# A change to a kernel

A Trainium2 kernel in Tile for eight cores. Each change is traced through the code before it is run; then its result is given, and at the end why.

## The inputs

From the reference program:

~~~python
D_MODEL = 1024
BATCH = 1
SEQ = 2048
DEPTH = 1
MIX_WIDTH = D_MODEL
GLA_WIDTH = MIX_WIDTH // 2
GLA_HEADS = 4
GLA_DV = GLA_WIDTH // GLA_HEADS
GLA_DK = GLA_DV // 2
GLA_KEY_WIDTH = GLA_HEADS * GLA_DK
GATE_RANK = 16
GATE_TAU = 16.0
CHUNK = 64
FNET_WIDTH = MIX_WIDTH - GLA_WIDTH
FNET_GROUPS = 4
FNET_GDIM = FNET_WIDTH // FNET_GROUPS
LN_EPS = 1e-5
RMS_EPS = 1e-6
DEEPNORM_ALPHA = (2.0 * DEPTH) ** 0.25
DEEPNORM_BETA = (8.0 * DEPTH) ** -0.25
_SPLITS = [GLA_KEY_WIDTH,
           GLA_KEY_WIDTH,
           GLA_WIDTH,
           GATE_RANK,
           GATE_RANK,
           GLA_WIDTH,
           FNET_WIDTH,
           FNET_WIDTH]
IN_WIDTH = sum(_SPLITS)
_OFFSETS = list(np.cumsum(_SPLITS)[:-1])
kernel_name = "hybrid_gla_fnet_deepnorm_encoder"
_drawn_inputs = setup_float32
def setup_float32(seed: int = 0) -> dict:
    key = jax.random.key(0)
    ks = jax.random.split(key, 12)
    x = jax.random.normal(ks[0], (BATCH, SEQ, D_MODEL), jnp.float32)
    w_in = jax.random.normal(ks[1], (DEPTH, D_MODEL, IN_WIDTH), jnp.float32) * D_MODEL ** -0.5
    v0, v1 = 2 * GLA_KEY_WIDTH, 2 * GLA_KEY_WIDTH + GLA_WIDTH
    w_in = w_in.at[:, :, v0:v1].multiply(DEEPNORM_BETA)
    w_gate_up_fwd = jax.random.normal(ks[2], (DEPTH, GATE_RANK, GLA_KEY_WIDTH), jnp.float32) * GATE_RANK ** -0.5
    b_gate_fwd = jax.random.normal(ks[3], (DEPTH, GLA_KEY_WIDTH), jnp.float32) * 0.1
    w_gate_up_bwd = jax.random.normal(ks[4], (DEPTH, GATE_RANK, GLA_KEY_WIDTH), jnp.float32) * GATE_RANK ** -0.5
    b_gate_bwd = jax.random.normal(ks[5], (DEPTH, GLA_KEY_WIDTH), jnp.float32) * 0.1
    gla_norm_g = 1.0 + 0.02 * jax.random.normal(ks[6], (DEPTH, GLA_WIDTH), jnp.float32)
    w_fnet = jax.random.normal(ks[7], (DEPTH, FNET_GROUPS, FNET_GDIM, FNET_GDIM), jnp.float32) * FNET_GDIM ** -0.5
    w_out = jax.random.normal(ks[8], (DEPTH, MIX_WIDTH, D_MODEL), jnp.float32) * (MIX_WIDTH ** -0.5 * DEEPNORM_BETA)
    ln_g = 1.0 + 0.02 * jax.random.normal(ks[9], (DEPTH, D_MODEL), jnp.float32)
    ln_b = 0.02 * jax.random.normal(ks[10], (DEPTH, D_MODEL), jnp.float32)
    return {"x": x, "w_in": w_in, "w_gate_up_fwd": w_gate_up_fwd, "b_gate_fwd": b_gate_fwd,
            "w_gate_up_bwd": w_gate_up_bwd, "b_gate_bwd": b_gate_bwd, "gla_norm_g": gla_norm_g,
            "w_fnet": w_fnet, "w_out": w_out, "ln_g": ln_g, "ln_b": ln_b}
def setup_float32(seed=0):
    import zlib
    import numpy as np
    out = dict(_drawn_inputs(seed))
    spreads = {}
    factors = {'w_gate_up_fwd': 4.062,
     'b_gate_fwd': 8.0,
     'w_gate_up_bwd': 3.977,
     'b_gate_bwd': 8.0,
     'gla_norm_g': 8.0,
     'ln_g': 2.85,
     'ln_b': 2.921}
    for name, (base, spread) in spreads.items():
        noise = np.random.default_rng([zlib.crc32(name.encode()), seed]).standard_normal(out[name].shape)
        drawn = base * np.exp(spread * noise) if base else spread * noise
        out[name] = __import__('jax').numpy.asarray(drawn.astype(out[name].dtype))
    for name, factor in factors.items():
        out[name] = (out[name] * factor).astype(out[name].dtype)
    return out
def setup_inputs():
    return {k: jnp.asarray(v).astype(jnp.bfloat16) for k, v in setup_float32(0).items()}
~~~

## The kernel

This version passes the check below. Lines that stand in the diff are not repeated here, as marked.

~~~python
import numpy as np
# ... lines 2 to 7 stand in the diff
ALU = mybir.AluOpType
NPBF = ml_dtypes.bfloat16
# ... lines 10 to 29 stand in the diff
        "SC": np.sin(2 * np.pi * s * t / 128),
        "O1": np.full((128, 128), 1.0 / 128),
    }
    off, o = {}, 0
    for k, v in parts.items():
        off[k] = o
        o += v.shape[1]
    return np.concatenate(list(parts.values()), 1).astype(NPBF), off
def _core_tables():
# ... lines 39 to 53 stand in the diff
    x, w_in, w_out = ins["x"], ins["w_in"], ins["w_out"]
    out = outs[0]
    cst_np, co = _shared_consts()
    ctab_np = _core_tables()
    cst_d = nc.inline_tensor(cst_np, name="cst_tab")
    ctab_d = nc.inline_tensor(ctab_np, name="core_tab")
    pid = nc.sync.partition_id()
    NCST = cst_np.shape[1]
    NTAB = ctab_np.shape[2]
    with tc.sbuf_pool(name="sb", bufs=1) as sb, tc.psum_pool(name="pp", bufs=8) as pp:
        def ps(shape, dtype=F32):
# ... lines 65 to 93 stand in the diff
        nc.gpsimd.dma_start(out=w2[32:33, 0:256], in_=ins["b_gate_fwd"][0:1, :])
# ... lines 95 to 108 stand in the diff
        eps_l = T([128, 1], F32, name="eps_l")
# ... lines 110 to 153 stand in the diff
            p = ps([128, 512])
            mm(p[:], lhsT=gT[:, t * 128:(t + 1) * 128], rhs=w2[:], start=True, stop=True)
            y = sb.tile([128, 512], F32, name="gy", tag="f512", bufs=4)
            nc.vector.tensor_scalar(y[:], p[:], -40.0, None, op0=ALU.max)
            nc.scalar.activation(y[:], y[:], AF.Exp, scale=-1.0)
            nc.scalar.activation(y[:], y[:], AF.Ln, bias=1.0)
# ... lines 160 to 340 stand in the diff
            mm(pm[:].rearrange("p a i -> p (a i)"), lhsT=C("O1"), rhs=o2[:], start=True, stop=True)
            rr = sb.tile([128, 2, 256], F32, name="rr", tag="f512", bufs=4)
            nc.scalar.activation(rr[:], pm[:], AF.Ln, bias=eps_r[:])
            nc.scalar.activation(rr[:], rr[:], AF.Exp, scale=-0.5)
# ... lines 345 to 397 stand in the diff
~~~

## The check

Each version is built for the chip and then run in the instruction-level simulator with its race detector on. The run must end, and the outputs must be finite and agree with the reference within bounds. A version can fail by a data race, a semaphore race, a deadlock, NaN or inf, wrong values, a read of memory that it has not written, or a refusal by the build. The simulator fills memory that was never written with NaN and refuses most reads of bytes that still belong to an earlier tile. Tile gives a tile its slot at its first write; tiles of one tag take their slots in the order in which the code first writes them, while other ready work may be reordered; a deadlock over slots is found when the kernel is built. The race detector takes semaphore waits and drains, with what follows from them, as order. Queue order serves between TensorE's matmuls and transposes, except in the row-tile case below; on another engine it does not order a compute instruction's write after an earlier compute instruction's read, whatever the distance. It also counts as data races, when nothing orders them, two engines on one PSUM bank and 32-partition quadrant, reads included; two matmuls from different row tiles of one tiling mode into one bank and quadrant; and two Pool instructions in which different Q7 cores both read or both write the same 16 partitions, the cores being counted from each operand's start partition. A wait on an engine's compute instruction covers its earlier compute instructions. Most reads of SBUF or PSUM bytes last written under another tensor's name are refused, padding included.

## Change 1, to the kernel above

~~~diff
--- before.py
+++ after.py
@@ -2,6 +2,7 @@
 import ml_dtypes
 import concourse.bass as bass
 from concourse import mybir
+from concourse.replica_groups import get_cc_xor_peer_info
 BF = mybir.dt.bfloat16
 F32 = mybir.dt.float32
 AF = mybir.ActivationFunctionType
@@ -10,20 +11,20 @@
 S, D = 2048, 1024
 GROUPS = [list(range(8))]
 ALPHA = 2.0 ** 0.25
+KN = 129
 def input_shard_spec():
     return {}
 def _shared_consts():
     r = np.arange(128)
     i_ = np.eye(128)
-    j_ = i_[::-1]
     s, t = r[:, None], r[None, :]
     f = -1.0 / 16.0
     parts = {
-        "A": np.concatenate([i_, i_], 1),
-        "B": np.concatenate([j_, -j_], 1),
+        "I": i_,
+        "J": i_[::-1],
+        "ON": np.full((128, 128), f),
         "TF": np.concatenate([(s <= t) * 1.0 - (s <= 63), (s <= t) * 1.0, (s > t) * 1.0], 1) * f,
         "TB": np.concatenate([(s >= t) * 1.0 - (s >= 64), (s >= t) * 1.0, (s < t) * 1.0], 1) * f,
-        "ON": np.full((128, 128), f),
         "MF": (s < t) * 1.0 + 2.0 * (s == t),
         "MB": (s > t) * 1.0,
         "CC": np.cos(2 * np.pi * s * t / 128),
@@ -39,15 +40,14 @@
     n = np.arange(1024) + 0.5
     tabs = []
     for c in range(8):
-        k = np.arange(256) + 256 * c
+        k = np.arange(KN) + 128 * c
         th = 2 * np.pi * n[:, None] * k[None, :] / S
-        cs = np.cos(th).reshape(8, 128, 256).transpose(1, 0, 2).reshape(128, 2048)
-        sn = np.sin(th).reshape(8, 128, 256).transpose(1, 0, 2).reshape(128, 2048)
-        al = 0.5 * np.cos(np.pi * k / S)[None].repeat(128, 0)
-        be = 0.5 * np.sin(np.pi * k / S)[None].repeat(128, 0)
-        cp = np.arange(8)
-        cm = np.stack([cp < c, cp < c, cp > c, cp > c], 1).reshape(1, 32).repeat(128, 0)
-        tabs.append(np.concatenate([al, be, cm, cs, sn], 1))
+        cs = np.cos(th).reshape(8, 128, KN).transpose(1, 0, 2)
+        sn = np.sin(th).reshape(8, 128, KN).transpose(1, 0, 2)
+        ko = np.concatenate([k[0:128], k[128:0:-1]])
+        al = np.cos(np.pi * ko / S)[None].repeat(128, 0)
+        be = np.sin(np.pi * ko / S)[None].repeat(128, 0)
+        tabs.append(np.concatenate([cs.reshape(128, -1), sn.reshape(128, -1), al, be], 1))
     return np.stack(tabs).astype(NPBF)
 def kernel(tc, ins, outs):
     nc = tc.nc
@@ -65,29 +65,26 @@
             return pp.tile(shape, dtype, tag="ps", name="ps")
         def T(shape, dtype=BF, name=None):
             return sb.tile(shape, dtype, name=name)
+        nc.scalar.preload_act_table_set("natural_log_exp_and_others")
         cst = T([128, NCST], name="cst")
-        xa = T([128, D], name="xa")
-        xb = T([128, D], name="xb")
-        xo = T([128, 2, D], name="xo")
+        xab = T([128, 2, D], name="xab")
+        wvg = T([128, 8, 544], name="wvg")
         wbig = sb.tile([128, 4, 8, 512], BF, name="wbig", tag="big")
-        wu, wqk, wv, wzf = (wbig[:, i] for i in range(4))
-        wgz = T([128, 8, 544], name="wgz")
+        wqk, wu, wzg, wzf = (wbig[:, i] for i in range(4))
         wo = T([128, 8, D], name="wo")
         w2 = T([33, 512], name="w2")
         wf = T([128, 512], name="wf")
-        tab = T([128, 544], name="tab")
-        dft = T([128, 4096], name="dft")
+        tab = T([128, NTAB], name="tab")
         lng = T([128, D], name="lng")
         lnb = T([128, D], name="lnb")
         gg = T([128, 4], name="gg")
-        def win(c0, c1):
-            return w_in[0, :, c0:c1].rearrange("(a p) c -> p a c", p=128)
-        nc.sync.dma_start(out=xa[:], in_=x[0, bass.ds(pid * 128, 128), :])
-        nc.sync.dma_start(out=xb[:], in_=x[0, bass.ds(pid * (-128) + 1920, 128), :])
+        def win(c0, c1, a0=0, a1=8):
+            return w_in[0, a0 * 128:a1 * 128, c0:c1].rearrange("(a p) c -> p a c", p=128)
         nc.scalar.dma_start(out=cst[:], in_=cst_d[:, :])
-        nc.sync.dma_start(out=wu, in_=win(1568, 2080))
-        nc.sync.dma_start(out=xo[:], in_=x[0, bass.ds(pid * 256, 256), :].rearrange("(t p) d -> p t d", p=128))
-        nc.scalar.dma_start(out=wgz[:], in_=win(1024, 1568))
+        nc.sync.dma_start(out=xab[:, 0, :], in_=x[0, bass.ds(pid * 128, 128), :])
+        nc.sync.dma_start(out=xab[:, 1, :], in_=x[0, bass.ds(pid * (-128) + 1920, 128), :])
+        nc.sync.dma_start(out=wvg[:, 0:4], in_=win(512, 1056, 0, 4))
+        nc.sync.dma_start(out=wvg[:, 4:8], in_=win(512, 1056, 4, 8))
         nc.gpsimd.memset(w2[:], 0.0)
         nc.gpsimd.dma_start(out=w2[0:16, 0:256], in_=ins["w_gate_up_fwd"][0, :, :])
         nc.gpsimd.dma_start(out=w2[16:32, 256:512], in_=ins["w_gate_up_bwd"][0, :, :])
@@ -95,14 +92,14 @@
         nc.gpsimd.dma_start(out=w2[32:33, 256:512], in_=ins["b_gate_bwd"][0:1, :])
         nc.gpsimd.dma_start(out=gg[:], in_=ins["gla_norm_g"][0, :].rearrange("(h p) -> p h", p=128))
         nc.sync.dma_start(out=wqk, in_=win(0, 512))
-        nc.scalar.dma_start(out=wv, in_=win(512, 1024))
-        nc.gpsimd.dma_start(out=wf[:].rearrange("p (g d) -> p g d", g=4), in_=ins["w_fnet"][0].rearrange("g c d -> c g d"))
-        nc.sync.dma_start(out=tab[:], in_=ctab_d[bass.ds(pid, 1), :, 0:544].rearrange("o p f -> p (o f)"))
-        nc.sync.dma_start(out=dft[:], in_=ctab_d[bass.ds(pid, 1), :, 544:NTAB].rearrange("o p f -> p (o f)"))
-        nc.scalar.dma_start(out=wzf, in_=win(2080, 2592))
+        nc.sync.dma_start(out=wu, in_=win(1568, 2080))
+        nc.sync.dma_start(out=wzg, in_=win(1056, 1568))
+        nc.sync.dma_start(out=wzf, in_=win(2080, 2592))
+        nc.sync.dma_start(out=wf[:].rearrange("p (g d) -> p g d", g=4), in_=ins["w_fnet"][0].rearrange("g c d -> c g d"))
+        nc.sync.dma_start(out=tab[:], in_=ctab_d[bass.ds(pid, 1), :, :].rearrange("o p f -> p (o f)"))
         nc.sync.dma_start(out=wo[:], in_=w_out[0].rearrange("(a p) d -> p a d", p=128))
-        nc.gpsimd.dma_start(out=lng[:], in_=ins["ln_g"][0, :].partition_broadcast(128))
-        nc.gpsimd.dma_start(out=lnb[:], in_=ins["ln_b"][0, :].partition_broadcast(128))
+        nc.sync.dma_start(out=lng[:], in_=ins["ln_g"][0, :].partition_broadcast(128))
+        nc.sync.dma_start(out=lnb[:], in_=ins["ln_b"][0, :].partition_broadcast(128))
         def C(name, lo=0, n=128):
             return cst[:, co[name] + lo: co[name] + lo + n]
         eps_r = T([128, 1], F32, name="eps_r")
@@ -110,44 +107,22 @@
         nc.vector.memset(eps_r[:], 1e-6)
         nc.vector.memset(eps_l[:], 1e-5)
         mm = nc.tensor.matmul
-        xeo = T([128, 8, 256], name="xeo")
-        for i in range(4):
-            p = ps([128, 2, 256])
-            for j in range(2):
-                d = 2 * i + j
-                mm(p[:, j, :], lhsT=xa[:, d * 128:(d + 1) * 128], rhs=C("A", 0, 256), start=True, stop=False)
-                mm(p[:, j, :], lhsT=xb[:, d * 128:(d + 1) * 128], rhs=C("B", 0, 256), start=False, stop=True)
-            if i % 2 == 0:
-                nc.vector.tensor_copy(xeo[:, 2 * i:2 * i + 2, :], p[:])
-            else:
-                nc.scalar.copy(xeo[:, 2 * i:2 * i + 2, :], p[:])
-        umine = T([128, 1024], name="umine")
-        for e in range(2):
-            p = ps([128, 512])
-            for d in range(8):
-                mm(p[:], lhsT=xeo[:, d, e * 128:(e + 1) * 128], rhs=wu[:, d, :], start=d == 0, stop=d == 7)
-            if e == 0:
-                nc.vector.tensor_copy(umine[:, 0:512], p[:])
-            else:
-                nc.scalar.copy(umine[:, 512:1024], p[:])
-        uall = T([128, 8, 1024], name="uall")
-        with tc.collective(replica_groups=GROUPS, shared_outs=[uall[:]], sems=1) as cc:
-            inc = cc.remote_dma_broadcast_einops(uall[:], umine[:], remote_sem=cc.sems[0], repeat="R p f -> S p R f")
-            cc.wait_inc(cc.sems[0], inc, acquire=[uall[:]])
         xT = T([128, 8, 256], name="xT")
         for t in range(2):
             p = ps([128, 8, 128], BF)
             for d in range(8):
-                nc.tensor.transpose(p[:, d, :], xo[:, t, d * 128:(d + 1) * 128], C("A"))
+                nc.tensor.transpose(p[:, d, :], xab[:, t, d * 128:(d + 1) * 128], C("I"))
             if t == 0:
                 nc.vector.tensor_copy(xT[:, :, 0:128], p[:])
             else:
                 nc.scalar.copy(xT[:, :, 128:256], p[:])
+        xTr = T([128, 8, 128], name="xTr")
+        nc.gpsimd.tensor_copy(xTr[:], xT[:, :, 255:127:-1])
         gT = T([33, 256], name="gT")
         nc.gpsimd.memset(gT[32:33, :], 1.0)
         p = ps([32, 256])
         for d in range(8):
-            mm(p[:], lhsT=wgz[:, d, 0:32], rhs=xT[:, d, :], start=d == 0, stop=d == 7)
+            mm(p[:], lhsT=wvg[:, d, 512:544], rhs=xT[:, d, :], start=d == 0, stop=d == 7)
         nc.vector.tensor_copy(gT[0:32, :], p[:])
         L = []
         for t in range(2):
@@ -160,181 +135,185 @@
             l = T([128, 512], name=f"L{t}")
             nc.vector.scalar_tensor_tensor(l[:], p[:], -1.0, y[:], op0=ALU.mult, op1=ALU.max)
             L.append(l)
-        qT = T([128, 2, 2, 128], name="qT")
-        kT = T([128, 2, 2, 128], name="kT")
+        v = []
+        for t in range(2):
+            p = ps([128, 512])
+            for d in range(8):
+                mm(p[:], lhsT=xT[:, d, t * 128:(t + 1) * 128], rhs=wvg[:, d, 0:512], start=d == 0, stop=d == 7)
+            vt = T([128, 512], name=f"v{t}")
+            nc.scalar.copy(vt[:], p[:])
+            v.append(vt)
         def projT(w, c0):
             p = ps([128, 2, 256])
             for j in range(2):
                 for d in range(8):
                     mm(p[:, j, :], lhsT=w[:, d, c0 + j * 128:c0 + (j + 1) * 128], rhs=xT[:, d, :], start=d == 0, stop=d == 7)
             return p
+        qT = T([128, 2, 2, 128], name="qT")
+        kT = T([128, 2, 2, 128], name="kT")
         p = projT(wqk, 256)
         nc.vector.tensor_copy(kT[:].rearrange("p a t i -> p a (t i)"), p[:])
-        p = projT(wqk, 0)
-        nc.vector.tensor_scalar(qT[:].rearrange("p a t i -> p a (t i)"), p[:], 0.125, None, op0=ALU.mult)
-        v = []
-        for t in range(2):
-            p = ps([128, 512])
-            for d in range(8):
-                mm(p[:], lhsT=xT[:, d, t * 128:(t + 1) * 128], rhs=wv[:, d, :], start=d == 0, stop=d == 7)
-            vt = T([128, 512], name=f"v{t}")
-            nc.scalar.copy(vt[:], p[:])
-            v.append(vt)
         pk = ps([128, 2, 2, 128], BF)
         for t in range(2):
             for a in range(2):
-                nc.tensor.transpose(pk[:, t, a, :], kT[:, a, t, :], C("A"))
-        kd = []
-        for t in range(2):
-            p = ps([128, 512])
-            mm(p[:, 0:256], lhsT=C("TF", 256), rhs=L[t][:, 0:256], start=True, stop=t == 1)
-            if t == 0:
-                mm(p[:, 0:256], lhsT=C("ON"), rhs=L[1][:, 0:256], start=False, stop=True)
-            mm(p[:, 256:512], lhsT=C("TB", 256), rhs=L[t][:, 256:512], start=True, stop=t == 0)
-            if t == 1:
-                mm(p[:, 256:512], lhsT=C("ON"), rhs=L[0][:, 256:512], start=False, stop=True)
-            en = sb.tile([128, 2, 256], BF, name="en", tag="en", bufs=2)
-            nc.scalar.activation(en[:].rearrange("p a b -> p (a b)"), p[:], AF.Exp)
-            kt = T([128, 2, 256], name=f"kd{t}")
-            for a in range(2):
-                nc.vector.tensor_tensor(kt[:, a, :], pk[:, t].rearrange("p a i -> p (a i)"), en[:, a, :], op=ALU.mult)
-            kd.append(kt)
-        kvmine = T([128, 520], name="kvmine")
-        pt = ps([128, 4])
+                nc.tensor.transpose(pk[:, t, a, :], kT[:, a, t, :], C("I"))
+        send = T([128, 8, 2, 66], name="send")
+        pt = ps([128, 4, 2])
         for dr in range(2):
             for a in range(2):
                 for t in range(2):
-                    mm(pt[:, dr * 2 + a:dr * 2 + a + 1], lhsT=L[t][:, dr * 256 + a * 128:dr * 256 + (a + 1) * 128],
-                       rhs=C("ON", 0, 1), start=t == 0, stop=t == 1)
-        nc.vector.tensor_copy(kvmine[:, 512:516], pt[:])
-        nc.vector.tensor_tensor(kvmine[:, 516:520], pt[:], kvmine[:, 512:516], op=ALU.subtract)
-        p = ps([128, 4, 128])
+                    s = t if dr == 0 else 1 - t
+                    mm(pt[:, dr * 2 + a, s:s + 1], lhsT=L[t][:, dr * 256 + a * 128:dr * 256 + (a + 1) * 128],
+                       rhs=C("ON", 0, 1), start=True, stop=True)
+        dec = T([128, 4, 2], F32, name="dec")
+        nc.scalar.activation(dec[:], pt[:], AF.Exp)
+        s5 = send[:].rearrange("p (e h) s f -> p e h s f", h=2)
+        for vh in range(2):
+            nc.vector.tensor_copy(s5[:, :, vh, :, 64], dec[:])
+            nc.vector.tensor_tensor(s5[:, :, vh, :, 65], dec[:], s5[:, :, vh, :, 64], op=ALU.subtract)
+        for t in range(2):
+            p = ps([128, 512])
+            mm(p[:, 0:256], lhsT=C("TF", 256), rhs=L[t][:, 0:256], start=True, stop=True)
+            mm(p[:, 256:512], lhsT=C("TB", 256), rhs=L[t][:, 256:512], start=True, stop=True)
+            en = sb.tile([128, 2, 256], BF, name="en", tag="en", bufs=2)
+            nc.scalar.activation(en[:].rearrange("p a b -> p (a b)"), p[:], AF.Exp)
+            kd = sb.tile([128, 2, 256], BF, name="kd", tag="kd", bufs=2)
+            nc.vector.tensor_tensor(kd[:], pk[:, t].rearrange("p a i -> p (a i)").unsqueeze(1).broadcast_to([128, 2, 256]), en[:], op=ALU.mult)
+            p = ps([128, 2, 4, 64])
+            for dr in range(2):
+                for h in range(4):
+                    r0 = 64 * (h % 2)
+                    mm(p[r0:r0 + 64, dr, 2 * (h // 2):2 * (h // 2) + 2, :].rearrange("p a f -> p (a f)"), lhsT=kd[:, dr, h * 64:(h + 1) * 64],
+                       rhs=v[t][:, h * 128:(h + 1) * 128], start=True, stop=True)
+            nc.vector.tensor_copy(send[:, 0:4, t, 0:64], p[:, 0])
+            nc.scalar.copy(send[:, 4:8, 1 - t, 0:64], p[:, 1])
+        recv = T([128, 8, 2, 66], name="recv")
+        with tc.collective(replica_groups=GROUPS, shared_outs=[recv[:]], sems=1) as cc:
+            inc = cc.remote_dma_broadcast_einops(recv[:].rearrange("p r s f -> p r (s f)"), send[:].rearrange("p r s f -> p r (s f)"),
+                                                 remote_sem=cc.sems[0], rearrange="R P S F -> S P R F")
+            cc.wait_inc(cc.sems[0], inc, acquire=[recv[:]])
+        pA = ps([128, 512])
+        for d in range(8):
+            mm(pA[:], lhsT=xT[:, d, 0:128], rhs=wu[:, d, :], start=d == 0, stop=d == 7)
+        ua = T([128, 512], F32, name="ua")
+        nc.scalar.copy(ua[:], pA[:])
+        pB = ps([128, 512])
+        for d in range(8):
+            mm(pB[:], lhsT=xTr[:, d, :], rhs=wu[:, d, :], start=d == 0, stop=d == 7)
+        umine = T([128, 1024], name="umine")
+        nc.vector.tensor_tensor(umine[:, 0:512], ua[:], pB[:], op=ALU.add)
+        nc.vector.tensor_tensor(umine[:, 512:1024], ua[:], pB[:], op=ALU.subtract)
+        uall = T([128, 8, 1024], name="uall")
+        with tc.collective(replica_groups=GROUPS, shared_outs=[uall[:]], sems=1) as cc:
+            inc = cc.remote_dma_broadcast_einops(uall[:], umine[:], remote_sem=cc.sems[0], repeat="R p f -> S p R f")
+            cc.wait_inc(cc.sems[0], inc, acquire=[uall[:]])
+        dsum = T([128, 8, 2], F32, name="dsum")
+        nc.vector.tensor_tensor(dsum[:], recv[:, :, :, 64], recv[:, :, :, 65], op=ALU.add)
+        st = T([128, 16, 64], F32, name="st")
+        back = T([128, 8, 2, 64], name="back")
+        nc.vector.memset(st[:, 0, :], 0.0)
+        order = [(r, 0) for r in range(8)] + [(r, 1) for r in range(7, -1, -1)]
+        for i in range(15):
+            r, s = order[i]
+            nc.vector.scalar_tensor_tensor(st[:, i + 1, :], st[:, i, :], dsum[:, r, s:s + 1], recv[:, r, s, 0:64], op0=ALU.mult, op1=ALU.add)
+            if i == 6:
+                nc.scalar.copy(back[:, :, 0, :], st[:, 0:8, :])
+        nc.scalar.copy(back[:, :, 1, :], st[:, 15:7:-1, :])
+        Sin = T([128, 2, 8, 64], name="Sin")
+        with tc.collective(replica_groups=GROUPS, shared_outs=[Sin[:]], sems=1) as cc:
+            inc = cc.remote_dma_broadcast_einops(Sin[:], back[:], remote_sem=cc.sems[0], rearrange="R P S s F -> S P s R F")
+            cc.wait_inc(cc.sems[0], inc, acquire=[Sin[:]])
+        p = projT(wqk, 0)
+        nc.vector.tensor_scalar(qT[:].rearrange("p a t i -> p a (t i)"), p[:], 0.125, None, op0=ALU.mult)
+        Adiag, qS = [[None, None], [None, None]], []
         for dr in range(2):
-            for h in range(4):
-                r0 = 64 * (h % 2)
-                for t in range(2):
-                    mm(p[r0:r0 + 64, dr * 2 + h // 2, :], lhsT=kd[t][:, dr, h * 64:(h + 1) * 64],
-                       rhs=v[t][:, h * 128:(h + 1) * 128], start=t == 0, stop=t == 1)
-        nc.vector.tensor_copy(kvmine[:, 0:512], p[:].rearrange("p a b -> p (a b)"))
-        kvall = T([128, 8, 520], name="kvall")
-        with tc.collective(replica_groups=GROUPS, shared_outs=[kvall[:]], sems=1) as cc:
-            inc = cc.remote_dma_broadcast_einops(kvall[:], kvmine[:], remote_sem=cc.sems[0], repeat="R p f -> S p R f")
-            cc.wait_inc(cc.sems[0], inc, acquire=[kvall[:]])
-        Adiag, Aoff, qS, kws, qos = [[None, None], [None, None]], [None, None], [], [], []
-        for dr in range(2):
-            ex = T([128, 2, 2, 3, 128], name=f"ex{dr}")
+            ex = T([128, 2, 2, 2, 128], name=f"ex{dr}")
             nx = T([128, 2, 2, 128], name=f"nx{dr}")
             for t in range(2):
+                p = ps([128, 2, 256])
                 for a in range(2):
-                    p = ps([128, 384])
-                    mm(p[:], lhsT=L[t][:, dr * 256 + a * 128:dr * 256 + (a + 1) * 128],
-                       rhs=C("TB" if dr else "TF", 0, 384), start=True, stop=True)
-                    nc.scalar.activation(ex[:, a, t].rearrange("p k i -> p (k i)"), p[:], AF.Exp)
-                    nc.scalar.activation(nx[:, a, t, :], p[:, 0:128], AF.Exp, scale=-1.0)
+                    mm(p[:, a, :], lhsT=L[t][:, dr * 256 + a * 128:dr * 256 + (a + 1) * 128],
+                       rhs=C("TB" if dr else "TF", 0, 256), start=True, stop=True)
+                nc.scalar.activation(ex[:, t].rearrange("p a k i -> p a (k i)"), p[:], AF.Exp)
+                nc.scalar.activation(nx[:, t], p[:, :, 0:128], AF.Exp, scale=-1.0)
             qm = T([128, 2, 2, 128], name=f"qm{dr}")
             km = T([128, 2, 2, 128], name=f"km{dr}")
             qs = T([128, 2, 2, 128], name=f"qs{dr}")
-            qo = T([128, 2, 128], name=f"qo{dr}")
-            kw = T([128, 2, 128], name=f"kw{dr}")
-            tq, tk = (1, 0) if dr == 0 else (0, 1)
-            nc.vector.tensor_tensor(qm[:], qT[:], ex[:, :, :, 0, :], op=ALU.mult)
-            nc.vector.tensor_tensor(km[:], kT[:], nx[:], op=ALU.mult)
-            nc.vector.tensor_tensor(qs[:, :, tk, :], qT[:, :, tk, :], ex[:, :, tk, 1, :], op=ALU.mult)
-            nc.vector.tensor_tensor(qo[:], qT[:, :, tq, :], ex[:, :, tq, 1, :], op=ALU.mult)
-            nc.vector.tensor_tensor(kw[:], kT[:, :, tk, :], ex[:, :, tk, 2, :], op=ALU.mult)
-            edge = 127 if dr == 0 else 0
-            for a in range(2):
-                nc.vector.tensor_scalar(qs[:, a, tq, :], qo[:, a, :], ex[:, a, tk, 1, edge:edge + 1], None, op0=ALU.mult)
+            for t in range(2):
+                nc.vector.tensor_tensor(qm[:, t], qT[:, :, t, :], ex[:, t, :, 0, :], op=ALU.mult)
+                nc.vector.tensor_tensor(km[:, t], kT[:, :, t, :], nx[:, t], op=ALU.mult)
+                nc.vector.tensor_tensor(qs[:, t], qT[:, :, t, :], ex[:, t, :, 1, :], op=ALU.mult)
             qS.append(qs)
-            kws.append(kw)
-            qos.append(qo)
             m = C("MB" if dr else "MF").unsqueeze(1).broadcast_to([128, 4, 128])
             for j in range(2):
                 r = slice(64 * j, 64 * j + 64)
                 p = ps([128, 2, 2, 128])
                 for t in range(2):
                     for a in range(2):
-                        mm(p[:, t, a, :], lhsT=km[r, a, t, :], rhs=qm[r, a, t, :], start=True, stop=True)
+                        mm(p[:, t, a, :], lhsT=km[r, t, a, :], rhs=qm[r, t, a, :], start=True, stop=True)
                 A = T([128, 2, 2, 128], name=f"A{dr}{j}")
                 nc.vector.tensor_tensor(A[:].rearrange("p t a i -> p (t a) i"), p[:].rearrange("p t a i -> p (t a) i"), m, op=ALU.mult)
                 Adiag[dr][j] = A
-        for j in range(2):
-            r = slice(64 * j, 64 * j + 64)
-            p = ps([128, 2, 2, 128])
-            for dr in range(2):
-                for a in range(2):
-                    mm(p[:, dr, a, :], lhsT=kws[dr][r, a, :], rhs=qos[dr][r, a, :], start=True, stop=True)
-            A = T([128, 2, 2, 128], name=f"Ao{j}")
-            nc.scalar.copy(A[:], p[:])
-            Aoff[j] = A
-        def silu2(p, dst):
-            th = sb.tile([128, 2, 256], F32, name="th", tag="f512", bufs=4)
-            nc.scalar.activation(th[:], p[:], AF.Tanh, scale=0.5)
-            nc.vector.scalar_tensor_tensor(dst, th[:], 1.0, p[:], op0=ALU.add, op1=ALU.mult)
-        gh = T([128, 4], F32, name="gh")
-        nc.vector.tensor_scalar(gh[:], gg[:], 0.5, None, op0=ALU.mult)
+        nc.scalar.preload_act_table_set("silu_and_others")
         szg = T([128, 4, 256], name="szg")
         for i in range(2):
-            p = projT(wgz, 32 + i * 256)
-            silu2(p, szg[:, 2 * i:2 * i + 2, :])
-            for j in range(2):
-                h = 2 * i + j
-                nc.vector.tensor_scalar(szg[:, h, :], szg[:, h, :], gh[:, h:h + 1], None, op0=ALU.mult)
+            p = projT(wzg, i * 256)
+            nc.scalar.activation(szg[:, 2 * i:2 * i + 2, :], p[:], AF.Silu)
+        nc.vector.tensor_tensor(szg[:], szg[:], gg[:].unsqueeze(2).broadcast_to([128, 4, 256]), op=ALU.mult)
         szf = T([128, 4, 2, 256], name="szf")
-        ab = tab[:, 0:512].rearrange("p (a k) -> p a k", a=2)
+        ab = tab[:, 16 * KN:16 * KN + 512].rearrange("p (a k) -> p a k", a=2)
         for i in range(2):
             p = projT(wzf, i * 256)
             s = sb.tile([128, 2, 256], BF, name="sf", tag="sf", bufs=2)
-            silu2(p, s[:])
+            nc.scalar.activation(s[:], p[:], AF.Silu)
             for j in range(2):
                 nc.vector.tensor_tensor(szf[:, 2 * i + j], s[:, j, :].unsqueeze(1).broadcast_to([128, 2, 256]), ab, op=ALU.mult)
-        cm = tab[:, 512:544].rearrange("p (c a) -> p c a", a=4)
-        tf = [T([128, 16, 2], F32, name=f"tf{i}") for i in range(3)]
-        tb = [T([128, 16, 2], F32, name=f"tb{i}") for i in range(3)]
-        for i in range(3):
-            nc.gpsimd.memset(tf[i][:], 0.0)
-            nc.gpsimd.memset(tb[i][:], 0.0)
-        tot = T([128, 8, 4], F32, name="tot")
-        nc.vector.tensor_tensor(tot[:], kvall[:, :, 512:516], kvall[:, :, 516:520], op=ALU.add)
-        nc.vector.tensor_tensor(tf[0][:, 0:8, :], tot[:, :, 0:2], cm[:, :, 0:2], op=ALU.mult)
-        nc.vector.tensor_tensor(tb[0][:, 8:16, :], tot[:, :, 2:4], cm[:, :, 2:4], op=ALU.mult)
-        gx = T([128, 8, 4], F32, name="gx")
-        nc.vector.tensor_tensor(tf[1][:, 0:8, :], tf[0][:, 1:9, :], tf[0][:, 2:10, :], op=ALU.add)
-        nc.vector.tensor_tensor(tf[2][:, 0:8, :], tf[1][:, 0:8, :], tf[1][:, 2:10, :], op=ALU.add)
-        nc.vector.tensor_tensor(gx[:, :, 0:2], tf[2][:, 0:8, :], tf[2][:, 4:12, :], op=ALU.add)
-        nc.vector.tensor_tensor(tb[1][:, 8:16, :], tb[0][:, 7:15, :], tb[0][:, 6:14, :], op=ALU.add)
-        nc.vector.tensor_tensor(tb[2][:, 8:16, :], tb[1][:, 8:16, :], tb[1][:, 6:14, :], op=ALU.add)
-        nc.vector.tensor_tensor(gx[:, :, 2:4], tb[2][:, 8:16, :], tb[2][:, 4:12, :], op=ALU.add)
-        gw = T([128, 8, 4], F32, name="gw")
-        nc.scalar.activation(gw[:], gx[:], AF.Exp)
-        nc.vector.tensor_tensor(gw[:], gw[:], cm, op=ALU.mult)
-        acc = T([128, 4, 128], F32, name="acc")
-        Sin = T([128, 4, 128], name="Sin")
-        for i in range(7):
-            for dp in range(4):
-                c = i if dp < 2 else i + 1
-                src = kvall[:, c, dp * 128:(dp + 1) * 128]
-                dst = Sin if i == 6 else acc
-                if i == 0:
-                    nc.vector.tensor_scalar(dst[:, dp, :], src, gw[:, c, dp:dp + 1], None, op0=ALU.mult)
-                else:
-                    nc.vector.scalar_tensor_tensor(dst[:, dp, :], src, gw[:, c, dp:dp + 1], acc[:, dp, :], op0=ALU.mult, op1=ALU.add)
         mix = T([128, 8, 256], name="mix")
+        m1 = T([128, 512], name="m1")
+        m2 = T([128, 512], name="m2")
+        nm2 = T([128, 512], name="nm2")
+        p = ps([128, 512])
+        mm(p[:], lhsT=C("CC"), rhs=wf[:], start=True, stop=True)
+        nc.scalar.activation(m1[:], p[:], AF.Copy, scale=1.0 / 512)
+        p = ps([128, 512])
+        mm(p[:], lhsT=C("SC"), rhs=wf[:], start=True, stop=True)
+        nc.scalar.activation(m2[:], p[:], AF.Copy, scale=1.0 / 512)
+        nc.scalar.activation(nm2[:], p[:], AF.Copy, scale=-1.0 / 512)
+        dv = tab[:, 0:16 * KN].rearrange("p (e a k) -> p e a k", e=2, a=8)
+        for g in range(4):
+            p = ps([128, 2, KN])
+            for e in range(2):
+                for a in range(8):
+                    mm(p[:, e, :], lhsT=uall[:, a, e * 512 + g * 128:e * 512 + (g + 1) * 128], rhs=dv[:, e, a, :], start=a == 0, stop=a == 7)
+            rt = sb.tile([128, 2, KN], BF, name="rt", tag="rt", bufs=2)
+            nc.scalar.copy(rt[:], p[:])
+            gs = slice(g * 128, (g + 1) * 128)
+            p2 = ps([128, 2, 2, 128])
+            fw, bw = slice(0, 128), slice(128, 0, -1)
+            first = True
+            for q, s, sl, mo in ((0, 0, fw, nm2), (0, 1, bw, m2), (1, 0, fw, m2), (1, 1, bw, nm2)):
+                mm(p2[:, q, s, :], lhsT=m1[:, gs], rhs=rt[:, q, sl], start=True, stop=False)
+                mm(p2[:, q, s, :], lhsT=mo[:, gs], rhs=rt[:, 1 - q, sl], start=False, stop=True)
+            yt = sb.tile([128, 2, 256], BF, name="yt", tag="yt", bufs=2)
+            nc.vector.tensor_tensor(yt[:], p2[:].rearrange("p q s i -> p q (s i)"), szf[:, g], op=ALU.mult)
+            nc.vector.tensor_tensor(mix[:, 4 + g, :], yt[:, 0, :], yt[:, 1, :], op=ALU.add)
+        nc.scalar.preload_act_table_set("natural_log_exp_and_others")
         for j in range(2):
             po = ps([128, 2, 256])
             r = slice(64 * j, 64 * j + 64)
+            first = True
             for a in range(2):
                 h = 2 * a + j
-                vh = [v[t][:, h * 128:(h + 1) * 128] for t in range(2)]
-                mm(po[:, a, 0:128], lhsT=vh[0], rhs=Adiag[0][j][:, 0, a, :], start=a == 0, stop=False)
-                mm(po[:, a, 0:128], lhsT=vh[0], rhs=Adiag[1][j][:, 0, a, :], start=False, stop=False)
-                mm(po[:, a, 128:256], lhsT=vh[0], rhs=Aoff[j][:, 0, a, :], start=False, stop=False)
-                mm(po[:, a, 128:256], lhsT=vh[1], rhs=Adiag[0][j][:, 1, a, :], start=False, stop=False)
-                mm(po[:, a, 128:256], lhsT=vh[1], rhs=Adiag[1][j][:, 1, a, :], start=False, stop=False)
-                mm(po[:, a, 0:128], lhsT=vh[1], rhs=Aoff[j][:, 1, a, :], start=False, stop=False)
+                for t in range(2):
+                    for dr in range(2):
+                        mm(po[:, a, t * 128:(t + 1) * 128], lhsT=v[t][:, h * 128:(h + 1) * 128], rhs=Adiag[dr][j][:, t, a, :], start=first, stop=False)
+                        first = False
             for a in range(2):
-                for dr in range(2):
-                    mm(po[:, a, :], lhsT=Sin[r, dr * 2 + a, :], rhs=qS[dr][r, a].rearrange("p t i -> p (t i)"), start=False, stop=a == 1 and dr == 1)
+                for t in range(2):
+                    for dr in range(2):
+                        s = t if dr == 0 else 1 - t
+                        mm(po[:, a, t * 128:(t + 1) * 128], lhsT=Sin[r, s, dr * 4 + a * 2:dr * 4 + a * 2 + 2, :].rearrange("p h f -> p (h f)"),
+                           rhs=qS[dr][r, t, a, :], start=False, stop=a == 1 and t == 1 and dr == 1)
             o2 = sb.tile([128, 512], BF, name="o2", tag="o2", bufs=2)
             nc.scalar.activation(o2[:], po[:].rearrange("p a i -> p (a i)"), AF.Square)
             pm = ps([128, 2, 256])
@@ -345,53 +324,35 @@
             rz = sb.tile([128, 2, 256], F32, name="rz", tag="f512", bufs=4)
             nc.vector.tensor_tensor(rz[:], rr[:], szg[:, j:4:2, :], op=ALU.mult)
             nc.vector.tensor_tensor(mix[:, j:4:2, :], po[:], rz[:], op=ALU.mult)
-        m1 = T([128, 512], name="m1")
-        m2 = T([128, 512], name="m2")
-        nm2 = T([128, 512], name="nm2")
-        p = ps([128, 512])
-        mm(p[:], lhsT=C("CC"), rhs=wf[:], start=True, stop=True)
-        nc.scalar.activation(m1[:], p[:], AF.Copy, scale=1.0 / 512)
-        p = ps([128, 512])
-        mm(p[:], lhsT=C("SC"), rhs=wf[:], start=True, stop=True)
-        nc.scalar.activation(m2[:], p[:], AF.Copy, scale=1.0 / 512)
-        nc.scalar.activation(nm2[:], p[:], AF.Copy, scale=-1.0 / 512)
-        dv = dft[:].rearrange("p (e a k) -> p e a k", e=2, a=8)
-        for g in range(4):
-            p = ps([128, 2, 256])
-            for e in range(2):
-                for a in range(8):
-                    mm(p[:, e, :], lhsT=uall[:, a, e * 512 + g * 128:e * 512 + (g + 1) * 128], rhs=dv[:, e, a, :], start=a == 0, stop=a == 7)
-            rt = sb.tile([128, 2, 256], BF, name="rt", tag="rt", bufs=2)
-            nc.scalar.copy(rt[:], p[:])
-            gs = slice(g * 128, (g + 1) * 128)
-            p2 = ps([128, 2, 256])
-            mm(p2[:].rearrange("p a k -> p (a k)"), lhsT=m1[:, gs], rhs=rt[:].rearrange("p a k -> p (a k)"), start=True, stop=False)
-            mm(p2[:, 0, :], lhsT=nm2[:, gs], rhs=rt[:, 1, :], start=False, stop=False)
-            mm(p2[:, 1, :], lhsT=m2[:, gs], rhs=rt[:, 0, :], start=False, stop=True)
-            yt = sb.tile([128, 2, 256], BF, name="yt", tag="yt", bufs=2)
-            nc.vector.tensor_tensor(yt[:], p2[:], szf[:, g], op=ALU.mult)
-            nc.vector.tensor_tensor(mix[:, 4 + g, :], yt[:, 0, :], yt[:, 1, :], op=ALU.add)
         res = T([128, 2, D], name="res")
-        for t in range(2):
-            h = sb.tile([128, D], F32, name="h", tag="h", bufs=2)
-            st = sb.tile([128, 2, 6], F32, name="st", tag="st", bufs=2)
-            for n in range(2):
-                p = ps([128, 512])
-                for e in range(8):
-                    mm(p[:], lhsT=mix[:, e, t * 128:(t + 1) * 128], rhs=wo[:, e, n * 512:(n + 1) * 512], start=e == 0, stop=e == 7)
-                nc.vector.scalar_tensor_tensor(h[:, n * 512:(n + 1) * 512], xo[:, t, n * 512:(n + 1) * 512], ALPHA, p[:], op0=ALU.mult, op1=ALU.add)
-                nc.vector.bn_stats(st[:, n, :], h[:, n * 512:(n + 1) * 512])
-            mv = sb.tile([128, 2], F32, name="mv", tag="mv", bufs=2)
-            nc.vector.bn_aggr(mv[:], st[:].rearrange("p a b -> p (a b)"))
-            rs = sb.tile([128, 1], F32, name="rs", tag="rs", bufs=2)
-            nc.scalar.activation(rs[:], mv[:, 1:2], AF.Ln, bias=eps_l[:])
-            nc.scalar.activation(rs[:], rs[:], AF.Exp, scale=-0.5)
-            hn = sb.tile([128, D], BF, name="hn", tag="hn", bufs=2)
-            nc.vector.tensor_scalar(hn[:], h[:], mv[:, 0:1], rs[:], op0=ALU.subtract, op1=ALU.mult)
-            nc.vector.tensor_tensor(hn[:], hn[:], lng[:], op=ALU.mult)
-            nc.vector.tensor_tensor(res[:, t, :], hn[:], lnb[:], op=ALU.add)
-        rall = sb.tile([128, 8, 2, D], BF, name="rall", tag="big")
-        with tc.collective(replica_groups=GROUPS, shared_outs=[rall[:]], sems=1) as cc:
-            inc = cc.remote_dma_broadcast_einops(rall[:], res[:], remote_sem=cc.sems[0], repeat="R p t f -> S p R t f")
-            cc.wait_inc(cc.sems[0], inc, acquire=[rall[:]])
-        nc.sync.dma_start(out=out[0].rearrange("(r t p) d -> p r t d", p=128, t=2), in_=rall[:])
+        rall = sb.tile([128, 2, 8, D], BF, name="rall", tag="big")
+        with tc.collective(replica_groups=GROUPS, shared_outs=[rall[:]], sems=2) as cc:
+            for t in range(2):
+                h = sb.tile([128, D], F32, name="h", tag="h", bufs=2)
+                stt = sb.tile([128, 2, 6], F32, name="stt", tag="stt", bufs=2)
+                for n in range(2):
+                    p = ps([128, 512])
+                    for i, e in enumerate((4, 5, 6, 7, 0, 2, 1, 3)):
+                        mm(p[:], lhsT=mix[:, e, t * 128:(t + 1) * 128], rhs=wo[:, e, n * 512:(n + 1) * 512], start=i == 0, stop=i == 7)
+                    hs = slice(n * 512, (n + 1) * 512)
+                    nc.vector.scalar_tensor_tensor(h[:, hs], xab[:, t, hs], ALPHA, p[:], op0=ALU.mult, op1=ALU.add)
+                    nc.vector.bn_stats(stt[:, n, :], h[:, hs])
+                mv = sb.tile([128, 2], F32, name="mv", tag="mv", bufs=2)
+                nc.vector.bn_aggr(mv[:], stt[:].rearrange("p a b -> p (a b)"))
+                rs = sb.tile([128, 1], F32, name="rs", tag="rs", bufs=2)
+                nc.scalar.activation(rs[:], mv[:, 1:2], AF.Ln, bias=eps_l[:])
+                nc.scalar.activation(rs[:], rs[:], AF.Exp, scale=-0.5)
+                hn = sb.tile([128, D], BF, name="hn", tag="hn", bufs=2)
+                nc.vector.tensor_scalar(hn[:], h[:], mv[:, 0:1], rs[:], op0=ALU.subtract, op1=ALU.mult)
+                nc.vector.tensor_tensor(hn[:], hn[:], lng[:], op=ALU.mult)
+                nc.vector.tensor_tensor(res[:, t, :], hn[:], lnb[:], op=ALU.add)
+                total = sum(bin(get_cc_xor_peer_info(r, r).peer_dma_mask).count("1") for r in range(8))
+                for arm in tc.SwitchCoreId([mybir.EngineType.Pool], n=128):
+                    r = arm.logical % 8
+                    peer = get_cc_xor_peer_info(arm.logical, r)
+                    slot = r if t == 0 else 7 - r
+                    cc.remote_dma(rall[:, t, slot, :], res[:, t, :], remote_sem=cc.sems[t], pid=peer.peer_pid,
+                                  routing_id=peer.peer_routing_id, dma_engine_mask=peer.peer_dma_mask)
+                    if r == 0:
+                        cc.wait_inc(cc.sems[t], total, acquire=[rall[:, t]])
+                nc.sync.dma_start(out=out[0, t * 1024:(t + 1) * 1024, :].rearrange("(r p) d -> p r d", p=128), in_=rall[:, t])
~~~

### Trace

1. Hunks in order.
 - Import of `get_cc_xor_peer_info`.
 - `_shared_consts`: "A"/"B" become "I"/"J"; "ON" moves.
 - `_core_tables`: 129 frequencies per core, no 0.5, no `cm` mask.
 - Loads: `xa`, `xb`, `xo` become `xab`; `wvg` and `wbig` views are reassigned; one `tab`.
 - `xeo` is replaced by `xT` and a reversed Pool copy `xTr`; `v` moves up.
 - `kvmine`/`kvall` become `send`/`recv`, a scan in `st`, then `back`/`Sin`. `ex`, `qm`, `km`, `qs` become t-major; `Aoff` goes.
 - Silu replaces the tanh form; FNet moves up and uses reversed slices.
 - The output broadcast becomes `remote_dma` calls inside `tc.SwitchCoreId`.

2. Tables. Each core now owns blocks c and 15-c of 128 tokens. `k` is 128c..128c+128, and `ko` is `k[0:128]` followed by `k[128:0:-1]`. For token m = 2048-k, the half-sample grid gives cos' = -cos and sin' = sin; al' = -al, be' = be. The product is (m1·R0 + m2·R1)·al + (m1·R1 - m2·R0)·be. The tuples `(0, 1, bw, m2)` and `(1, 1, bw, nm2)` give exactly that. The dropped 0.5 matches true Silu replacing a doubled one; the 0.5 in `gh` goes for the same reason. `16 * KN` = 2064 is where `al` begins, and the row is 2576 wide.

3. Is `umine` the same fold? `xT[:, :, 255:127:-1]` visits 255..128, so column i is token 2047-(128c+i). `ua` plus and minus `pB` are the sum and difference. `ua` is in SBUF, so each VectorE instruction has one PSUM tensor. `xTr` is SBUF to SBUF, which Pool may do.

4. SBUF space. The tiles total roughly 184 KiB per partition, against about 208 KiB usable. `rall` is 2·8·1024·2 = 32768 bytes, equal to `wbig`, under tag "big". The space fits.

5. PSUM groups. `p2` is 2·2·128 fp32 = one bank; each pair of matmuls ends before the next `start=True`, so a clear of the bits hits only finished groups. In `po`, only the very first matmul has `start=first` true, and the later columns find clear bits and overwrite, then accumulate. This is the idiom the Trainium skill's PSUM page allows for disjoint columns. `Sin` matmuls of one `po` use only row tile 64j. `p` of [128, 2, KN] is 1032 bytes.

6. The send layout. `p[r0:r0+64, dr, 2a:2a+2]` puts state dr·4+a·2+vh into `send`'s index, and `s5` uses e = dr·2+a, h = vh: the same index. The slot is `t` forward, `1 - t` backward, both in `pt` and in the copies. All 66 columns are written, so no unwritten bytes are sent.

7. The scan. Does it visit blocks in order? Forward: (0,0)..(7,0) are blocks 0..7, then (7,1)..(0,1) are 8..15. Backward slot 0 is t = 1, so 15..8, then 7..0. Trip i=0 writes `st[:, 1]`; i=6 writes `st[:, 7]`, and then `back[:, :, 0]` reads 0..7, all written (0 by the memset). Trip i=14 writes `st[:, 15]`, and `st[:, 15:7:-1]` reads 15..8, so r gets 15-r. `Sin` from "R P S s F -> S P s R F" is [P, s, R, F], read with the same s rule. Numbers agree.

8. Intra-block terms. `ex[:, t]` is [a, k, i], matching `p` [128, 2, 256]. `qm[:, t]`, `km[:, t]`, `qs[:, t]` are indexed [t, a] and read as `km[r, t, a, :]` and `qS[dr][r, t, a, :]`. `kd` uses the third columns, `C("TF", 256)`, per block; the removed "ON" cross-block terms are now carried by the scan.

9. PSUM slots: `pk` stays live across the `pt` and `p` tiles until the second `kd`; about four of eight are held. No tile later than these is needed to free `pk`. The order closes.

10. The last collective. In `get_cc_xor_peer_info(arm.logical, r)` with `r = arm.logical % 8`, the xor of 1 with 1, 3 with 3, and 7 with 7 is 0. Every core therefore sends `res[:, t, :]` to rank 0 of its group. Does any send reach core 3? It would need a peer equal to 3, and no arm gives one. `total` sums eight senders' masks, which fits one receiver, and `if r == 0:` alone waits. On core 0 the slots `r` and `7 - r` give rows 128r and 1024+128(7-r), correct.

11. What do the other cores read? The closing line `nc.sync.dma_start(out=out[0, t * 1024:(t + 1) * 1024, :]..., in_=rall[:, t])` stands outside the arms, so cores 1 to 7 run it too. On core 3 nothing has written `rall`: no local instruction and no remote DMA. Its bytes are the "big" slot, last written by the loads of `wqk`, `wu`, `wzg` and `wzf` under the name `wbig`. The read on core 3 is of bytes last written under another tensor's name, which the check refuses. The removed broadcast wrote `rall` on all cores before this read.

12. Could something excuse it? `shared_outs=[rall[:]]` and `acquire=[rall[:, t]]` may make the builder treat the range as written, so the build need not object; at run time the wait exists only in arm r = 0. Whether the simulator regards a shared range as cleared of its old name is not printed, nor whether outputs of all cores are compared. If neither objected, core 0's output would be right. If the refusal were absent but all cores were compared, core 3's output would hold weights.

13. Order elsewhere: on core 0, Pool waits on `cc.sems[0]` before sending t = 1, but the other cores wait on nothing from core 0's second send, so no cycle. The two halves have separate semaphores.

14. Weighing. The arithmetic, layouts, banks and space close. The one place that does not is the `rall` read on cores 1 to 7, certain on every schedule if the memory check covers those cores. Forecast: the run is refused there, with a pass as the main alternative if only core 0's data is held to account.

Verdict before the run: it reads memory that it has not written, or goes out of bounds (chance of passing: 42 in 100).

### Result

The version read memory that it had not written, or went out of bounds.

~~~text
concourse.bass_interp.WorkerFailure: Worker process crashed during simulation: 3 (exit code 1), 5 (exit code 1)
Worker 3 raised RuntimeError: Attempt to read data for sbuf tensor rall_710 (id: 81) accessed memory that's potentially conflicting with
- wbig_106 (line 72, id: 9)
(The other workers' errors are in this exception's `raised`, and on stderr.)
~~~

## Trying a fix

Steps 10 and 11 found this: `rall_710` is the tile that worker 3's store reads, and `wbig_106` (line 72) is the earlier owner of its "big" slot. The repair tried here delivers every row wherever the unconditional store runs; a store confined to rank 0 would leave the other cores' `out` unwritten.

~~~diff
--- before.py
+++ after.py
@@ -347,12 +347,7 @@
                 nc.vector.tensor_tensor(hn[:], hn[:], lng[:], op=ALU.mult)
                 nc.vector.tensor_tensor(res[:, t, :], hn[:], lnb[:], op=ALU.add)
-                total = sum(bin(get_cc_xor_peer_info(r, r).peer_dma_mask).count("1") for r in range(8))
-                for arm in tc.SwitchCoreId([mybir.EngineType.Pool], n=128):
-                    r = arm.logical % 8
-                    peer = get_cc_xor_peer_info(arm.logical, r)
-                    slot = r if t == 0 else 7 - r
-                    cc.remote_dma(rall[:, t, slot, :], res[:, t, :], remote_sem=cc.sems[t], pid=peer.peer_pid,
-                                  routing_id=peer.peer_routing_id, dma_engine_mask=peer.peer_dma_mask)
-                    if r == 0:
-                        cc.wait_inc(cc.sems[t], total, acquire=[rall[:, t]])
-                nc.sync.dma_start(out=out[0, t * 1024:(t + 1) * 1024, :].rearrange("(r p) d -> p r d", p=128), in_=rall[:, t])
+                inc = cc.remote_dma_broadcast_einops(rall[:, t], res[:, t, :], remote_sem=cc.sems[t], repeat="R p f -> S p R f")
+                cc.wait_inc(cc.sems[t], inc, acquire=[rall[:, t]])
+                for r in range(8):
+                    b = r if t == 0 else 15 - r
+                    nc.sync.dma_start(out=out[0, b * 128:(b + 1) * 128, :], in_=rall[:, t, r, :])
~~~

Each core now receives all eight slots of both halves, each half with its own semaphore, and its stores wait for that half. Slot r goes to block r or 15 - r, which covers the 16 blocks once. No space is added. The risks are a broadcast into a slice of the shared tile, two broadcasts in one collective, and arithmetic that the early stop hid. The call's form is otherwise that of `uall`, so a pass is likelier than not. Chance of passing: 77 in 100.

The patched version passed the check.

The run confirms that the refusal is gone and nothing else fails; it was not run on a chip. The patch cures the fault: every core's `rall` is filled before its store. It gives up the gather to rank 0 but keeps the two halves with separate semaphores. A store on rank 0 alone, which the try set aside, was not tested: nothing printed shows whether the other cores' outputs are compared. The eight split stores were not tested alone.

## Why change 1 failed

The rule that decides is the check's own text: most reads of bytes last written under another tensor's name are refused, here the store's, and it holds on each core for itself. That all sends go to rank 0 rests on `get_cc_xor_peer_info`, whose code is not printed; its name and the trace's reading agree with the message. Worker 5's error is not printed and is likely the same. Before the change, the broadcast wrote all of `rall` on every core ahead of the store.

The trace in hindsight. The forecast was right, and steps 10 and 11 decided it. The space total in step 4 recounts to about 183.9 KiB from the printed tiles, so it stands.

Step 13 is false where it says "Pool waits on `cc.sems[0]` before sending t = 1". `cc.wait_inc` has no `block_collective=True` here, so it holds no engine; later accesses to the buffer in `acquire=`, here the output DMA, wait. Step 10's "`if r == 0:` alone waits" has the same error: that line declares a count, and the wait falls on the read after the join. Step 12's "at run time the wait exists only in arm r = 0" is false too: a read after the join waits for the largest count announced in any arm, and the join pads the arms that announced less up to it.

The result settles one doubt of step 12: `shared_outs` and `acquire` do not clear the old name on core 2. Its other doubt stays open. The patched version fills the rows on all cores, so its pass does not tell whether all outputs are compared.

To carry over. When a broadcast becomes a send to fewer cores, check every read of the destination that still runs on the cores left out: there the tile may have no writer, as `rall` here. In a slot that an earlier tile used, as here, the read is then refused, as most such reads are.
